# A change to a kernel

A Trainium2 kernel in raw Bass for eight cores. Each change is traced through the code before it is run; then its result is given, and at the end why.

## The inputs

From the reference program:

~~~python
D_MODEL = 1024
BATCH = 4
SEQ = 4096
DEPTH = 1
MEM_LEN = 256
FOX_HEAD_DIM = 64
FOX_WIDTH = D_MODEL // 2
FOX_HEADS = FOX_WIDTH // FOX_HEAD_DIM
HGRN_KDIM = 128
HGRN_VDIM = 128
HGRN_WIDTH = D_MODEL - FOX_WIDTH
HGRN_HEADS = HGRN_WIDTH // HGRN_VDIM
IN_COLS = 3 * FOX_WIDTH + FOX_HEADS + 4 * HGRN_WIDTH
XATTN_HEADS = 4
XATTN_HEAD_DIM = D_MODEL // XATTN_HEADS
D_FF = 2816
CONV_WIDTH = 3
Q_BLOCK = 128
HGRN_CHUNK = 64
LN_EPS = 1e-5
RMS_EPS = 1e-6
ALPHA = (2.0 * DEPTH) ** 0.25
BETA = (8.0 * DEPTH) ** -0.25
def setup_inputs(seed: int = 0) -> dict:
    key = jax.random.key(seed)
    ks = jax.random.split(key, 24)
    f32 = jnp.float32
    nrm = lambda k, shp, s: jax.random.normal(k, shp, f32) * s
    d_is = D_MODEL ** -0.5
    col_scale = jnp.concatenate([
        jnp.ones((2 * FOX_WIDTH,), f32), jnp.full((FOX_WIDTH,), BETA, f32),
        jnp.ones((FOX_HEADS + 2 * HGRN_WIDTH,), f32), jnp.full((HGRN_WIDTH,), BETA, f32),
        jnp.ones((HGRN_WIDTH,), f32)])
    kv_scale = jnp.concatenate([jnp.ones((D_MODEL,), f32), jnp.full((D_MODEL,), BETA, f32)])
    return {
        'x': nrm(ks[0], (BATCH, SEQ, D_MODEL), 1.0),
        'mem': nrm(ks[1], (BATCH, MEM_LEN, D_MODEL), 1.0),
        'w_in': nrm(ks[2], (DEPTH, D_MODEL, IN_COLS), d_is) * col_scale,
        'b_fox_f': jax.random.uniform(ks[3], (DEPTH, FOX_HEADS), f32, 1.0, 4.0),
        'hgrn_lb_logits': nrm(ks[4], (DEPTH + 1, HGRN_WIDTH), 0.5),
        'hgrn_norm_g': 1.0 + nrm(ks[5], (DEPTH, HGRN_WIDTH), 0.02),
        'w_out': nrm(ks[6], (DEPTH, D_MODEL, D_MODEL), d_is * BETA),
        'ln1_g': 1.0 + nrm(ks[7], (DEPTH, D_MODEL), 0.02),
        'ln1_b': nrm(ks[8], (DEPTH, D_MODEL), 0.02),
        'xa_wq': nrm(ks[9], (DEPTH, D_MODEL, D_MODEL), d_is),
        'xa_wkv': nrm(ks[10], (DEPTH, D_MODEL, 2 * D_MODEL), d_is) * kv_scale,
        'xa_wo': nrm(ks[11], (DEPTH, D_MODEL, D_MODEL), d_is * BETA),
        'ln2_g': 1.0 + nrm(ks[12], (DEPTH, D_MODEL), 0.02),
        'ln2_b': nrm(ks[13], (DEPTH, D_MODEL), 0.02),
        'ffn_w_up': nrm(ks[14], (DEPTH, D_MODEL, 2 * D_FF), d_is),
        'ffn_conv_w': nrm(ks[15], (DEPTH, CONV_WIDTH, 2 * D_FF), CONV_WIDTH ** -0.5),
        'ffn_conv_b': nrm(ks[16], (DEPTH, 2 * D_FF), 0.02),
        'ffn_w_down': nrm(ks[17], (DEPTH, D_FF, D_MODEL), D_FF ** -0.5 * BETA),
        'ln3_g': 1.0 + nrm(ks[18], (DEPTH, D_MODEL), 0.02),
        'ln3_b': nrm(ks[19], (DEPTH, D_MODEL), 0.02),
    }
~~~

## The kernel

This version passes the check below. Parts that the changes do not touch are left out, as marked.

~~~python
from contextlib import ExitStack
import numpy as np
import concourse.bass as bass
import concourse.mybir as mybir
from concourse.bass_utils import run_bass_kernel_spmd
F32 = mybir.dt.float32
BF16 = mybir.dt.bfloat16
AF = mybir.ActivationFunctionType
ALU = mybir.AluOpType
D = 1024
NCH = 8
TCTX = 4096
SEG = 514
TP = 4 * SEG
# ... lines 15 to 35 left out
        self.sem, self.by, self.start, self.of = sem, by, start, of
        self.n, self.at, self.known = start, {}, False
    def __call__(self, *event):
        self.n += self.by
        self.at[event] = self.n
        return self.sem, self.by
    def past(self, *event):
        return self.sem, (self.at[event] if self.known else 1)
class Ring:
    def __init__(self, banks):
        self.banks, self.n, self.left, self.of = banks, 0, {}, {}
    def next(self, drained, *event, tag=None):
        i = self.banks[self.n % len(self.banks)]
        self.n += 1
        before = self.left.get(i)
        self.left[i] = (drained, event)
        self.of[event if tag is None else (tag, *event)] = i
        return i, before
# ... lines 54 to 69 left out
def build_program():
    nc = bass.Bass("TRN2", target_bir_lowering=False)
    dt_in = lambda n, sh: nc.dram_tensor(n, sh, F32, kind="ExternalInput").ap()
# ... lines 73 to 76 left out
    memP = dt_in("memP", [128, NCH * 256])
    wslab = dt_in("wslab", [68, 128, D])
# ... lines 79 to 90 left out
    with ExitStack() as es:
        uid = [0]
        def T(n, sh, dt, stack=es):
            uid[0] += 1
            return stack.enter_context(nc.sbuf_tensor("sb%d_%s" % (uid[0], n), sh, dt))
        spare = {"engine": [], "pool": [], "sp": []}
        def signals(names, of="engine"):
            out = []
            for n in names.split():
                if spare[of]:
                    sem, start = spare[of].pop(0)
                else:
                    uid[0] += 1
                    sem, start = es.enter_context(nc.semaphore("s%d_%s" % (uid[0], n))), 0
                out.append(Signal(sem, 1 if of == "engine" else 16, start, of))
            return out
        def stage(sigs, rings, pe, act, dve, pool, sp):
            run(nc, sigs, rings, pe, act, dve, pool, sp)
            for s in sigs:
                spare[s.of].append((s.sem, s.n))
        ps = [es.enter_context(nc.psum_tensor("ps%d" % i, [128, 512], F32)) for i in range(8)]
        pb = [p.bitcast(BF16) for p in ps]
        pp = T("pp", [128, PP_N], F32)
        cst = T("cst", [128, C_N], BF16)
        ones_v = T("ones_v", [128, 128], BF16)
        ones_1 = T("ones_1", [128, 128], BF16)
        lbt = T("lbt", [128, 16], F32)
        nbf = T("nbf", [128, 1], F32)
        ident = cst[:, C_ID:C_ID + 128]
        Ah = T("Ah", [128, NCH, 8], BF16)
        A = T("A", [128, NCH, TP], BF16)
        BASE = nc.sbuf_base - NCH * TP * 2
# ... lines 123 to 143 stand in the diff
                Qh = [M("Qh%d" % i, [128, 8], BF16) for i in range(2)]
                wff = M("wff", [128, NCH, 96], BF16)
                sel = M("sel", [96, 1024], BF16)
# ... lines 147 to 168 left out
                qr = M("qr", [128, 512], F32)
# ... lines 170 to 179 left out
                sth = M("sth", [128, 2], BF16)
                osb = M("osb", [128, 512], F32)
                osq = M("osq", [128, 512], BF16)
# ... lines 183 to 205 stand in the diff
                    return 8 * (n % 4) + 8
                STEPS = [(n, s) for n in range(16) for s in range(n_steps(n))]
                FIRST = {n: t for t, (n, s) in reversed(list(enumerate(STEPS)))}
# ... lines 209 to 212 left out
                def do(t, *phase):
                    plan.setdefault(t, []).append(phase)
                def fill(t, hold, *phase):
                    while True:
                        free = [b for b in busy if all(t + hold <= t0 or t >= t1 for t0, t1 in busy[b])]
                        if free:
                            b = min(free, key=lambda b: max([t1 for t0, t1 in busy[b] if t1 <= t], default=-100))
                            busy[b].append((t, t + hold))
                            bank_of[phase] = b
                            do(t, *phase)
                            return t
                        t += 1
                gates_at, f_end, drain, lg_at = {}, {}, {}, {}
                for n in range(16):
# ... lines 227 to 238 left out
                    for i, ph in enumerate(todo):
# ... lines 240 to 247 left out
                        if ph[0] == "gate":
                            gates_at[ph[1]] = t
                            do(t + 2, "scan", ph[1])
                            do(t + 3, "split", ph[1])
                            if ph[1] % 2:
                                do(t + 4, "own", ph[1])
                        elif ph == ("turn", b):
                            do(t + 2, "wq", j)
                        elif ph == ("f", n, 0):
                            f0_at = t
                        elif ph == ("f", n, 1):
                            f_at = t + 1
                        elif ph == ("g", n):
                            do(t + 2, "lg", n)
                            lg_at[n] = t + 2
                            if n < 15:
# ... lines 264 to 270 stand in the diff
                    if n:
                        assert bundle_end <= FIRST[n] + 1, (n, bundle_end, FIRST[n])
                    f_end[n] = f_at
                on = {}
                def put(t, *phase):
                    on[phase] = t
                    do(t, *phase)
                    return t
                def behind(t, *phase):
                    return max(t, on.get(phase, -100) + 1)
# ... lines 281 to 329 left out
                    t = fill(FIRST[n] + n_steps(n) + 2, 1, "ot", n)
                    do(t + 1, "ot_d", n)
                for n in range(1, 16):
                    assert drain["f", n, 0] > max(on["kd", n - 1], on["ktl", n - 1]), (n, drain["f", n, 0], on["kd", n - 1], on["ktl", n - 1])
                    assert drain["qr", n] > on["qe", n - 1], (n, drain["qr", n], on["qe", n - 1])
                    if n > 1:
                        assert drain["vi", n, 0, 0] > max(on["o", n - 2], on["ho", n - 2])
                        assert drain["g", n] > on["mixed", n - 2] and lg_at[n] > on["comb", n - 2]
                    assert on["comb", n] > lg_at[n] and on["qt", n] > drain["qr", n], n
                for p in range(4):
                    t = FIRST[4 * p + 3] + 6
                    do(t - 2, "mh", p)
                    t = fill(t, 1, "hs", p)
                    do(t, "hs_o", p)
                    do(t + 1, "hs_d", p)
                    do(t + 2, "hx", p)
                    t = fill(t + 4, 1, "hv", p)
# ... lines 347 to 355 stand in the diff
                def bank(*phase):
                    return ps[bank_of[phase]]
                left = {}
                def take(e, phase, drained, *event):
                    b = bank_of[phase]
                    before = left.get(b)
                    left[b] = (drained, event)
                    if before:
                        e.wait_ge(*before[0].past(*before[1]))
                    return ps[b]
                def go(e, phases, t):
                    for ph in plan.get(t, ()):
                        if ph[0] in phases:
                            phases[ph[0]](e, *ph[1:])
# ... lines 370 to 372 left out
                def pool_load(e, n, k):
                    e.wait_ge(*(g_ps.past(n - 1) if k else f_ps.past(n - 1, 0)))
                    e.dma_start(out=flat(xb[k]), in_=xP[2 * (n % 4) + k]).then_inc(*x_in[k](n))
                def pool_load_p(e, p):
                    if p >= 2:
                        e.wait_ge(*proj_ps.past("vi", 4 * (p - 2) + 3, 1, 1))
# ... lines 379 to 384 stand in the diff
                def pool_mh(e, p):
                    if p == 0:
                        e.wait_ge(*ckd.past(6))
# ... lines 388 to 398 left out
                def pool_keys(e, n):
# ... lines 400 to 409 left out
                def pool_states(e, n, k):
                    a, b = ((1, 5), (5, 9), (9, 10))[k]
                    e.wait_ge(*state.past(n, (3, 7, 8)[k]))
                    if k == 0 and n:
                        e.wait_ge(*o_ps.past(n - 1))
                        e.wait_ge(*ho_ps.past(n - 1))
                    e.tensor_copy(out=Sbf[:, a:b, :], in_=Sal[:, a:b, :]).then_inc(*state_b(n, k))
                def pool_mixed(e, n):
                    p, j = n // 4, n % 4
                    e.wait_ge(*gained.past(n))
                    e.tensor_tensor(out=A[:, 4 + p, SEG * j + 2:SEG * j + SEG], in0=osb[:], in1=gf[n % 2][:],
                                    op=ALU.mult).then_inc(*mixed(n))
                def pool(e):
                    e.dma_start(out=flat(wff), in_=wffP).then_inc(*wff_in())
                    e.dma_start(out=flat(xb[0]), in_=xP[0]).then_inc(*x_in[0](0))
                    e.dma_start(out=flat(WA[0]), in_=winA[0]).then_inc(*wa_in[0](0))
                    e.dma_start(out=flat(WB[0]), in_=winB[0]).then_inc(*wb_in[0](0))
                    e.dma_start(out=cst[:], in_=cst_d).then_inc(*cst_in())
                    e.dma_start(out=flat(xb[1]), in_=xP[1]).then_inc(*x_in[1](0))
                    e.dma_start(out=flat(xh), in_=xhP).then_inc(*xh_in())
# ... lines 430 to 436 stand in the diff
                    e.wait_ge(*w_out_in.past())
                def pe_scores(e, t):
                    n, s = STEPS[t]
# ... lines 440 to 447 left out
                    if p == 0 and s == 8 * j + 4:
                        e.wait_ge(*split.past("F2", j))
                        if j == 0:
                            e.wait_ge(*sel_in.past())
                    i = [0, 0]
                    for x in range(2):
                        i[x], before = sring.next(p_exp, t, x)
                        if before:
                            e.wait_ge(*before[0].past(*before[1]))
                    for x in range(2):
# ... lines 458 to 460 left out
                        if not diag:
                            mm.then_inc(*s_ps(t, x))
                    if diag:
                        for x in range(2):
                            h = 2 * p + x
                            e.matmul(ps[i[x]][:, 0:512 - off], sel[:, 128 * h:128 * h + 128], F2[j][:, off:512], start=False, stop=False)
                            e.matmul(ps[i[x]][:, 0:128], ident, cst[:, C_TRI:C_TRI + 128], start=False, stop=True).then_inc(*s_ps(t, x))
                def pe_values(e, t):
# ... lines 469 to 471 left out
                    first = 8 * j + 4
# ... lines 473 to 476 left out
                    if s >= 8 * j:
                        e.wait_ge(*proj.past("vi", n, (s - 8 * j) // 4, s % 4 // 2))
                    for x in range(2):
                        e.wait_ge(*p_exp.past(t, x))
# ... lines 481 to 486 left out
                        mm.then_inc(*pv(t, x))
# ... lines 488 to 524 left out
                    mm.then_inc(*proj_ps("vi", n, k, half))
# ... lines 526 to 591 left out
                    e.transpose(pb[bank_of["ht", p]][:, 0:8], Onh[:], ident[0:8, 0:8]).then_inc(*ht_ps(p))
# ... lines 593 to 634 left out
                def pe_halo_out(e, n):
                    pt = take(e, ("ho", n), hfin, "o", n)
                    e.wait_ge(*hsd.past(n))
                    e.wait_ge(*state_b.past(n, 0))
                    e.wait_ge(*qtd.past("e", n))
                    e.matmul(pt[:, 0:2], vt[n % 2][64:128, 3, :], sth[64:128, :], start=True, stop=False)
                    e.matmul(pt[:, 0:2], Sbf[:, 1, :], qe[:, 0:2], start=False, stop=True).then_inc(*ho_ps(n))
                def pe_out(e, n):
                    pt = take(e, ("o", n), o_sb, n)
                    e.wait_ge(*scd.past(n))
                    e.wait_ge(*state_b.past(n, 2))
# ... lines 646 to 651 left out
                                      stop=True, skip_group_check=True)
                    mm.then_inc(*o_ps(n))
                def pe_squares(e, n):
# ... lines 655 to 660 stand in the diff
                def pe(e):
                    left.clear()
                    phases = {"gate": pe_gate, "turn": pe_decays_turned, "k": pe_key, "vi": pe_value, "f": pe_forget, "q": pe_query,
# ... lines 664 to 670 stand in the diff
                        go(e, phases, t)
                        if 0 <= t < len(STEPS):
                            pe_values(e, t)
                def act_exps(e, t):
# ... lines 675 to 679 left out
                    for x in range(2):
                        no = 2 * t + x
                        if no >= NPT:
                            e.wait_ge(*pv.past((no - NPT) // 2, (no - NPT) % 2))
                        e.wait_ge(*s_ps.past(t, x))
                        e.activation(out=PT[no % NPT][:, 0:512 - off], in_=ps[sring.of.get((t, x), 0)][:, 0:512 - off], func=AF.Exp,
                                     scale=0.125, bias=Bk[j][:, kt, 2 * p + x:2 * p + x + 1]).then_inc(*p_exp(t, x))
# ... lines 687 to 714 left out
                def act_ends(e, n):
                    e.wait_ge(*cumd.past(n))
                    if n >= 2:
                        e.wait_ge(*state.past(n - 2, 9))
# ... lines 719 to 743 left out
                    e.activation(out=kdT[:].rearrange("p t n -> p (t n)"), in_=pb[bank_of["T", n]][:, :], func=AF.Copy).then_inc(*kdT_sb(n))
# ... lines 745 to 771 left out
                def act(e):
                    e.wait_ge(*pp_in.past())
                    e.activation(out=lbt[:, 8:16], in_=pp[:, PP_LBL:PP_LBL + 8], func=AF.Exp).then_inc(*lbexp())
                    phases = {"gate_d": act_gate, "wq": act_wq, "s1": act_s1, "s2": act_s2, "s3": act_s3, "s4": act_s4, "ends": act_ends,
# ... lines 776 to 868 left out
                    e.tensor_copy(out=vt[n % 2][:, t:t + 2, :], in_=src[:, :, 1, :]).then_inc(*proj("vi", n, k, half))
# ... lines 870 to 885 left out
                    e.tensor_copy(out=qr[:], in_=bank("qr", n)[:, :]).then_inc(*q_sb(n))
# ... lines 887 to 972 left out
                        e.tensor_tensor(out=sth[64:128, :], in0=bank("st", n, 2)[64:128, 256:258], in1=cst[64:128, C_HH:C_HH + 2],
                                        op=ALU.mult).then_inc(*hsd(n))
# ... lines 975 to 977 left out
                    e.tensor_copy(out=oh[:, p, 2 * j:2 * j + 2], in_=bank("ho", n)[:, 0:2]).then_inc(*hfin("o", n))
# ... lines 979 to 988 left out
                def dve_gain(e, n):
                    h = n // 4
                    e.wait_ge(*eu.past(n))
                    e.wait_ge(*o_sq.past(n))
                    e.scalar_tensor_tensor(out=osb[:], in0=osb[:], scalar=pp[:, PP_NG + h:PP_NG + h + 1], in1=lm[:], op0=ALU.mult,
                                           op1=ALU.mult).then_inc(*gained(n))
                def dve_scale(e, n):
                    p, j = n // 4, n % 4
                    for x in range(2):
                        if p == 0 and x == 0:
                            e.wait_ge(*wqd.past(j))
                        e.wait_ge(*pv.past(FIRST[n] + 8 * j + 3, x))
# ... lines 1001 to 1003 left out
                def dve_norm(e, n):
                    for x in range(2):
                        e.wait_ge(*pv.past(FIRST[n] + n_steps(n) - 1, x))
# ... lines 1007 to 1017 left out
                def dve_out_turned(e, n):
                    p, j = n // 4, n % 4
                    e.wait_ge(*ot_ps.past(n))
                    e.tensor_copy(out=A[:, p, SEG * j + 2:SEG * j + SEG], in_=pb[bank_of["ot", n]][:, 0:512]).then_inc(*ot_sb(n))
                def dve_halo_scores(e, p):
                    e.wait_ge(*mh_d.past(p, 1))
                    e.wait_ge(*hs_ps.past(p, 1))
                    e.scalar_tensor_tensor(out=Mh[:], in0=bank("hs", p)[:, 0:448].rearrange("p (x k q) -> p x k q", x=2, q=8), scalar=0.125,
                                           in1=Mh[:], op0=ALU.mult, op1=ALU.add).then_inc(*sh_d(p))
                def dve_halo_norm(e, p):
                    o = bank("hv", p)[0:8, 0:130].rearrange("p (x n) -> p x n", x=2)
                    e.wait_ge(*hv_ps.past(p))
# ... lines 1030 to 1034 left out
                    e.reciprocal(out=rch[:], in_=rch[:]).then_inc(*hnorm("inv", p))
                    e.wait_ge(*hnorm.past("inv", p))
                    e.tensor_tensor(out=Onh[:].rearrange("p (x n) -> p x n", x=2), in0=o[:, :, 0:64],
                                    in1=rch[:].unsqueeze(2).broadcast_to([8, 2, 64]), op=ALU.mult).then_inc(*hnorm("o", p))
# ... lines 1039 to 1044 stand in the diff
                    e.wait_ge(*hfin_a.past("l"))
                    e.wait_ge(*hfin_a.past("lg"))
                    e.scalar_tensor_tensor(out=qh[:], in0=qh[:], scalar=-0.5, in1=lh[:], op0=ALU.mult, op1=ALU.subtract).then_inc(*comb("h"))
                    e.tensor_tensor(out=oh[:], in0=oh[:], in1=gh[:], op=ALU.mult).then_inc(*hfin("g"))
                    e.wait_ge(*eu.past("h"))
                    e.wait_ge(*hfin.past("g"))
# ... lines 1051 to 1053 left out
                    d.then_inc(*hfin("A"))
                def dve(e):
# ... lines 1056 to 1073 left out
                    e.wait_ge(*misc.past("oml"))
                    e.tensor_scalar(out=lbt[:, 8:12], in0=lbt[:, 4:8], scalar1=-1.0, scalar2=None, op0=ALU.mult).then_inc(*misc("noml"))
                    phases = {"scan": dve_cumulate, "split": dve_gate_split, "own": dve_own, "turn_d": dve_decays_turned, "k_d": dve_key,
                              "vi_d": dve_value, "q_d": dve_query, "f_d": dve_forget, "qr_d": dve_query_r, "g_d": dve_out_gate,
# ... lines 1078 to 1084 stand in the diff
                            if s == n_steps(n) - 1:
                                dve_norm(e, n)
                            if s == 8 * (n % 4) + 3:
                                dve_scale(e, n)
                        go(e, phases, t)
                stage(sg + sp_s + po_s, [sring, ring], pe, act, dve, pool, sp)
        def post(A, W):
            QB5 = [(411 * b, 411 if b < 4 else TP - 411 * 4) for b in range(5)]
# ... lines 1093 to 1099 left out
            def outs(j):
                return min(411, TP - 2 - 411 * j)
            def at(n, sh, dt, offset):
                uid[0] += 1
                return nc.alloc_sbuf_tensor_at("at%d_%s" % (uid[0], n), sh, dt, offset=offset)
# ... lines 1105 to 1114 stand in the diff
            yo = [at("yo%d" % i, [128, D], F32, o_x + 4096 * (3 + i)) for i in range(2)]
            xo = [at("xo%d" % i, [128, D], F32, o_x + 4096 * (5 + i)) for i in range(2)]
            o_r = o_x + 32896
            xin = [at("xin%d" % i, [128, D], F32, o_r + 4096 * i) for i in range(2)]
            y = [at("y%d" % i, [128, D], F32, o_r + 8192 + 4096 * i) for i in range(2)]
            xb = [at("xb%d" % i, [128, D], BF16, o_r + 16384 + 2048 * i) for i in range(2)]
            QX = at("QX", [128, 2, TP], BF16, o_r)
            PX = at("PX", [128, 2, TP], BF16, o_r + 8224)
            rd = [at("rd%d" % i, [128, 412], F32, o_r + 16448 + 1664 * i) for i in range(2)]
            TA = [at("TA%d" % i, [128, 412], F32, o_r + (3328 * i if i < 2 else 8192)) for i in range(3)]
            TG = [at("TG%d" % i, [128, 412], F32, o_r + (3328 * i if i < 2 else 8192) + 1664) for i in range(3)]
            o_w = o_r + 20480
            WU = [at("WU%d" % i, [128, NCH, 128], BF16, o_w + 2048 * i) for i in range(4)]
            gb = at("gb", [128, 2, D], F32, o_w + 8192)
            junk = at("junk", [128, D], BF16, o_w + 16384)
            st = [at("st%d" % i, [128, 8], F32, o_w + 18432 + 32 * i) for i in range(2)]
# ... lines 1131 to 1150 stand in the diff
            def sp(e):
                e.dma_start(out=gb[:], in_=lnp[0:2, :].partition_broadcast(128)).then_inc(*gb_in(0))
                for t in range(NT):
                    r0, n = rows(t)
                    if t >= 2:
                        e.wait_ge(*res.past(0, t - 2, 1))
                    e.dma_start(out=xin[t % 2][0:n, :], in_=xn_d[r0:r0 + n, :]).then_inc(*x_in[t % 2](t))
                e.wait_ge(*xn.past(0, NT - 1))
                e.dma_start(out=gb[:], in_=lnp[2:4, :].partition_broadcast(128)).then_inc(*gb_in(1))
                for t in range(1, NT):
# ... lines 1161 to 1163 left out
                    e.wait_ge(*xn.past(1, t))
# ... lines 1165 to 1169 left out
                for t in range(16):
                    if t >= 3:
                        e.wait_ge(*res.past(2, t - 3, 1))
                    e.dma_start(out=xo_in[t % 3][:], in_=x2s[128 * t:128 * t + 128, :]).then_inc(*x2_in[t % 3](t))
                    if t >= 2:
                        e.wait_ge(*xn.past(2, t - 2))
                        e.dma_start(out=out[128 * (t - 2):128 * (t - 1), :], in_=xo[t % 2][:]).then_inc(*out_s[t % 2](t - 2))
                for t in range(14, 16):
                    e.wait_ge(*xn.past(2, t))
                    e.dma_start(out=out[128 * t:128 * (t + 1), :], in_=xo[t % 2][:]).then_inc(*out_s[t % 2](t))
# ... lines 1180 to 1196 stand in the diff
                            for br in range(2):
                                n = 24 + 2 * (i + 1) + br
                                wait_slab_used(e, n - 4)
                                e.dma_start(out=WU[n % 4][:].rearrange("p c n -> p (c n)"),
                                            in_=wslab[n]).then_inc(*slab_in[n % 4](n))
                        if j == 2:
                            e.wait_ge(*y_ps.past(1, NT - 1, 1))
                            e.dma_start(out=WD[:, i, :], in_=w_down[128 * i:128 * (i + 1), :]).then_inc(*wd_in(i))
                        m = outs(j)
                        k = (5 * i + j) % 3
                        if j == 0:
                            if 1 <= i < NT:
                                e.wait_ge(*x2_out[i % 4].past(i))
                            if i < NT:
                                e.wait_ge(*cast.past(1, i))
                            elif i < 21:
                                e.wait_ge(*y_ps.past(1, NT - 1, 1))
                            else:
                                e.wait_ge(*s_ps.past(3, 1, 4))
                        e.wait_ge(*conv0.past(i, j, 0))
# ... lines 1217 to 1236 stand in the diff
                    if before:
                        e.wait_ge(*before[0].past(*before[1]))
                    n = rows(t)[1] if ln < 2 else 128
                    for c in range(nk):
# ... lines 1241 to 1245 left out
                        mm = e.matmul(ps[i][0:n, :], lhsT, wgt[:, c, half * 512:(half + 1) * 512],
                                      start=(c == 0), stop=(c == nk - 1))
                    mm.then_inc(*y_ps(ln, t, half))
            def pe_turn(e, ln, t):
                r0, n = rows(t)
                if t >= 2:
                    e.wait_ge(*xt.past(ln, t - 2))
                e.wait_ge(*cast.past(ln, t))
                for c in range(NCH):
                    mm = e.transpose(turned[t % 2][:, c * 128:c * 128 + n], xb[t % 2][0:n, c * 128:(c + 1) * 128], ident[0:n, 0:n])
                mm.then_inc(*t_ps(ln, t))
            def pe_q(e, h, dc, b):
                n = 16 + 2 * h + dc
                c0, w = QB5[b]
                e.wait_ge(*slab_in[n % 4].past(n))
                i, before = ring.next(q_sb, h, dc, b, tag="q")
                if before:
                    e.wait_ge(*before[0].past(*before[1]))
                if h == 0:
                    e.wait_ge(*xt.past(0, last_tile(c0 + w - 1)))
                for c in range(NCH):
                    mm = e.matmul(ps[i][:, 0:w], WU[n % 4][:, c, :], XT[:, c, c0:c0 + w], start=(c == 0), stop=(c == NCH - 1))
                mm.then_inc(*q_ps(h, dc, b))
            def pe_scores(e, h):
                for b, (c0, w) in enumerate(QB5):
                    e.wait_ge(*q_sb.past(h, 1, b))
                    for mt in range(2):
                        i, before = ring.next(p_exp, h, mt, b, tag="s")
                        if before:
                            e.wait_ge(*before[0].past(*before[1]))
# ... lines 1276 to 1278 left out
                        mm.then_inc(*s_ps(h, mt, b))
            def pe_values(e, h):
                for b, (c0, w) in enumerate(QB5):
                    e.wait_ge(*p_exp.past(h, 1, b))
                    i, before = ring.next(d_inv, "ln", h, b, tag="d")
                    if before:
                        e.wait_ge(*before[0].past(*before[1]))
                    for mt in range(2):
                        mm = e.matmul(ps[i][:, 0:w], ones_1[:], PX[:, mt, c0:c0 + w], start=(mt == 0), stop=(mt == 1))
                    mm.then_inc(*d_ps(h, b))
                    for dv in range(2):
                        i, before = ring.next(o_sb, h, b, dv, tag="o")
                        if before:
                            e.wait_ge(*before[0].past(*before[1]))
# ... lines 1293 to 1295 left out
                        mm.then_inc(*o_ps(h, b, dv))
            def pe_up(e, i, j):
                w = outs(j) + 2
                if i == 0:
                    e.wait_ge(*xt.past(1, last_tile(411 * j + w - 1)))
                for br in range(2):
                    n = 24 + 2 * i + br
                    if j == 0:
                        e.wait_ge(*slab_in[n % 4].past(n))
                    k, before = ring.next(conv0, i, j, br, tag="u")
                    if before:
                        e.wait_ge(*before[0].past(*before[1]))
                    for c in range(NCH):
                        mm = e.matmul(ps[k][:, 0:w], WU[n % 4][:, c, :], XT[:, c, 411 * j:411 * j + w], start=(c == 0),
                                      stop=(c == NCH - 1))
                    mm.then_inc(*u_ps(i, j, br))
            def pe(e):
                for t in range(NT):
# ... lines 1314 to 1330 stand in the diff
                        for dc, b in q_order:
                            pe_q(e, h + 1, dc, b)
                    pe_values(e, h)
                    if h < 3:
                        pe_scores(e, h + 1)
                e.wait_ge(*wo_in.past())
                for t in range(NT):
                    if t:
                        e.wait_ge(*o_sb.past(3, min(4, (cols(t).stop - 1) // 411), 1))
                    else:
                        e.wait_ge(*o_sb.past("halo"))
# ... lines 1342 to 1349 left out
                e.wait_ge(*wd_in.past(NFT - 1))
# ... lines 1351 to 1355 left out
            def act_stat(e, ln, t):
# ... lines 1357 to 1359 left out
                e.wait_ge(*nmean.past(ln, t))
                if (ln, t) != (0, 0):
                    e.wait_ge(*stat.past("rs", ln, t - 1) if t else stat.past("rs", ln - 1, 15 if ln == 3 else NT - 1))
                e.activation(out=junk[0:n, :], in_=yb[0:n, :], func=AF.Square, bias=s[0:n, 2:3],
                             accum_out=s[0:n, 3:4]).then_inc(*stat("sq", ln, t))
                e.wait_ge(*stat.past("sq", ln, t))
                e.activation(out=s[0:n, 4:5], in_=s[0:n, 3:4], func=AF.Ln, bias=LN_EPS, scale=1.0 / D).then_inc(*stat("ln", ln, t))
                e.wait_ge(*stat.past("ln", ln, t))
                e.activation(out=s[0:n, 5:6], in_=s[0:n, 4:5], func=AF.Exp, scale=-0.5).then_inc(*stat("rs", ln, t))
            def act_cast(e, ln, t):
                n = rows(t)[1]
                if t >= 2:
                    e.wait_ge(*t_ps.past(ln, t - 2))
                e.wait_ge(*xn.past(ln, t))
                e.activation(out=xb[t % 2][0:n, :], in_=X1[t][0:n, :], func=AF.Copy).then_inc(*cast(ln, t))
            def act_turned(e, ln, t):
                n = rows(t)[1]
                e.wait_ge(*t_ps.past(ln, t))
                src = turned[t % 2][:].rearrange("p (c n) -> p c n", n=128)[:, :, 0:n]
                if t:
                    e.activation(out=XT[:, :, cols(t)], in_=src, func=AF.Copy).then_inc(*xt(ln, t))
# ... lines 1381 to 1384 left out
                else:
                    e.activation(out=XT[:, :, 0:2], in_=src[:, :, 0:2], func=AF.Copy)
                e.activation(out=dst[:, :, 1:4, 0:2], in_=src[:, :, 2:8].rearrange("p c (j q) -> p c j q", q=2),
                             func=AF.Copy).then_inc(*xt(ln, t))
            def act_norm(e, ln):
                for t in range(NT):
                    act_stat(e, ln, t)
                    if t >= 1:
# ... lines 1393 to 1411 stand in the diff
                        e.wait_ge(*s_ps.past(h, mt, b))
                        if h:
                            e.wait_ge(*o_ps.past(h - 1, b, 1))
                        e.activation(out=PX[:, mt, c0:c0 + w], in_=ps[ring.of.get(("s", h, mt, b), 0)][:, 0:w], func=AF.Exp,
                                     scale=1.0 / 16.0).then_inc(*p_exp(h, mt, b))
            def act_denominators(e, h):
                for b, (c0, w) in enumerate(QB5):
                    k = 5 * h + b
                    e.wait_ge(*d_ps.past(h, b))
                    if k >= 2:
                        e.wait_ge(*o_sb.past((k - 2) // 5, (k - 2) % 5, 1))
                    e.activation(out=rd[k % 2][:, 0:w], in_=ps[ring.of.get(("d", "ln", h, b), 0)][:, 0:w],
                                 func=AF.Ln).then_inc(*d_inv("ln", h, b))
                    e.wait_ge(*d_inv.past("ln", h, b))
                    e.activation(out=rd[k % 2][:, 0:w], in_=rd[k % 2][:, 0:w], func=AF.Exp, scale=-1.0).then_inc(*d_inv("exp", h, b))
            def act_tap(e, i, j, br):
# ... lines 1428 to 1432 left out
                elif j == 2:
                    e.wait_ge(*gmul.past(1, NT - 1))
# ... lines 1435 to 1560 left out
def _host_inputs(x, mem, w_in, b_fox_f, hgrn_lb_logits, hgrn_norm_g, w_out, ln1_g, ln1_b, xa_wq, xa_wkv, xa_wo,
# ... lines 1562 to 1598 left out
    wslab = np.concatenate([slabs(f(xa_wkv)[0]), slabs(f(xa_wq)[0]), up])
# ... lines 1600 to 1605 left out
    for core in range(8):
# ... lines 1607 to 1609 left out
        xh = xc[qpos]
        xn = np.concatenate([xh] + [xc[1024 * j + 512:1024 * j + 1024] for j in range(4)])
# ... lines 1612 to 1620 left out
def kernel(**inputs):
    in_maps = _host_inputs(**inputs)
    nc = build_program()
    res = run_bass_kernel_spmd(nc, in_maps, core_ids=list(range(8)))
# ... lines 1625 to 1631 left out
~~~

## The check

Each version is built for the chip and then run in the instruction-level simulator with its race detector on. The run must end, and the outputs must be finite and agree with the reference within bounds. A version can fail by a data race, a semaphore race, a deadlock, NaN or inf, wrong values, a read of memory that it has not written, or a refusal by the build. The simulator fills memory that was never written with NaN and refuses most reads of bytes that still belong to an earlier tile.

## Change 1, to the kernel above

~~~diff
--- before.py
+++ after.py
@@ -123,21 +123,25 @@
         TOP = nc.sbuf_usable_end // 64 * 64
         SLOT = 2064 * 2
         W = nc.alloc_sbuf_tensor_at("W", [128, NCH, D], BF16, offset=TOP - 5 * SLOT)
+        KmT = nc.alloc_sbuf_tensor_at("KmT", [128, NCH, 256], BF16, offset=TOP - SLOT)
+        Vm = nc.alloc_sbuf_tensor_at("Vm", [128, 2, D], BF16, offset=BASE + NCH * TP * 2)
         def mix():
             with ExitStack() as es_m:
                 def at(n, sh, dt, offset):
                     uid[0] += 1
                     return nc.alloc_sbuf_tensor_at("at%d_%s" % (uid[0], n), sh, dt, offset=(offset + 31) // 32 * 32)
                 M = lambda n, sh, dt: T(n, sh, dt, es_m)
+                def flat(t):
+                    return t[:].rearrange("p c n -> p (c n)")
                 xb = [at("xb%d" % i, [128, NCH, 512], BF16, TOP - 5 * SLOT + 8192 * i) for i in range(2)]
                 cs = [at("cs%d" % i, [96, 512], F32, BASE + 3 * TP * 2 + 2048 * i) for i in range(2)]
                 spt = at("spt", [96, 512], F32, BASE + 7 * TP * 2)
                 rest = at("rest", [96, 512], F32, BASE + 7 * TP * 2 + 2048)
                 F = [at("F%d" % i, [96, 512], BF16, BASE + 6 * TP * 2 + 1024 * i) for i in range(2)]
                 G = at("G", [96, 512], BF16, BASE + 6 * TP * 2 + 2048)
-                xh = M("xh", [128, NCH, 8], BF16)
                 WA = [M("WA%d" % i, [128, NCH, 384], BF16) for i in range(2)]
                 WB = [M("WB%d" % i, [128, NCH, 512], BF16) for i in range(2)]
+                xh = M("xh", [128, NCH, 8], BF16)
                 KT = [M("KT%d" % i, [128, TCTX], BF16) for i in range(2)]
                 V1 = [M("V1_%d" % i, [128, 32, 2, 65], BF16) for i in range(2)]
                 QT = [M("QT%d" % i, [128, 512], BF16) for i in range(2)]
@@ -183,23 +187,27 @@
                 lm = M("lm", [128, 512], F32)
                 qh, gh, oh, lh = [M(n, [128, 4, 8], F32) for n in ("qh", "gh", "oh", "lh")]
                 ohq = M("ohq", [128, 4, 8], BF16)
+                free = [KT[0][:], V1[0][:].rearrange("p k x n -> p (k x n)"), flat(WA[0])[:, 2048:], flat(WB[0])[:, 2048:]]
+                memb = flat(WB[0])[:, 0:2048].rearrange("p (c n) -> p c n", n=256)
+                mslab = [f[:, 1024 * i:1024 * i + 1024] for f, m in zip(free, (4, 4, 1, 2)) for i in range(m)]
                 assert nc.sbuf_base <= TOP - 5 * SLOT, nc.sbuf_base - TOP + 5 * SLOT
                 sg = signals("lbexp misc init gate_ps gate_exp gate_log cums split t_ps ckd bkd wqd proj_ps proj s_ps p_exp pv scaled "
                              "rcp normed ot_ps ot_sb mh_d hs_ps sh_d ph_exp hv_ps hnorm ht_ps h_sb f_ps zed sig kfac cumd ends tails "
                              "tail_e kdec mids e_neg e_mid e_cum q_ps q_sb qtd ktld g_ps g_sb lgd kt_ps kdT_sb sc_ps scd st_ps "
-                             "state state_b hsd ho_ps o_ps o_sb o_sq ss_ps ssl comb eu gained mixed hfin hfin_a hp_ps hp_sb")
+                             "state state_b hsd ho_ps o_ps o_sb o_sq ss_ps ssl comb eu gained mixed hfin hfin_a hp_ps hp_sb m_ps m_sb")
                 (lbexp, misc, init, gate_ps, gate_exp, gate_log, cums, split, t_ps, ckd, bkd, wqd, proj_ps, proj, s_ps, p_exp, pv, scaled,
                  rcp, normed, ot_ps, ot_sb, mh_d, hs_ps, sh_d, ph_exp, hv_ps, hnorm, ht_ps, h_sb, f_ps, zed, sig, kfac, cumd, ends, tails,
                  tail_e, kdec, mids, e_neg, e_mid, e_cum, q_ps, q_sb, qtd, ktld, g_ps, g_sb, lgd, kt_ps, kdT_sb, sc_ps, scd, st_ps, state,
-                 state_b, hsd, ho_ps, o_ps, o_sb, o_sq, ss_ps, ssl, comb, eu, gained, mixed, hfin, hfin_a, hp_ps, hp_sb) = sg
+                 state_b, hsd, ho_ps, o_ps, o_sb, o_sq, ss_ps, ssl, comb, eu, gained, mixed, hfin, hfin_a, hp_ps, hp_sb,
+                 m_ps, m_sb) = sg
                 sp_s = signals("pp_in hmask_in", "sp")
                 pp_in, hmask_in = sp_s
-                po_s = signals("cst_in x_in0 x_in1 xh_in wa_in0 wa_in1 wb_in0 wb_in1 wff_in sel_in w_out_in", "pool")
+                po_s = signals("cst_in x_in0 x_in1 xh_in wa_in0 wa_in1 wb_in0 wb_in1 wff_in sel_in w_out_in "
+                               "m_in0 m_in1 m_in2 m_in3 m_in4 m_in5 m_in6 m_in7", "pool")
                 cst_in, x_in, xh_in, wa_in, wb_in, wff_in, sel_in, w_out_in = (po_s[0], po_s[1:3], po_s[3], po_s[4:6], po_s[6:8], po_s[8],
                                                                                po_s[9], po_s[10])
+                m_in = po_s[11:19]
                 sring, ring = Ring([0, 1, 2, 3]), Ring([])
-                def flat(t):
-                    return t[:].rearrange("p c n -> p (c n)")
                 def chunks(t):
                     return t.rearrange("p (c s) -> p c s", s=64)
                 def n_steps(n):
@@ -264,7 +272,7 @@
                                 do(f0_at + 1, "load", n + 1, 0)
                                 do(t + 1, "load", n + 1, 1)
                             else:
-                                do(t + 1, "load_w")
+                                do(t + 9, "load_w")
                             if j == 0 and p < 3:
                                 do(t + 14, "load_p", p + 1)
                     bundle_end = t + 1
@@ -347,9 +355,18 @@
                     do(t + 1, "hv_d", p)
                     t = fill(t + 2, 1, "ht", p)
                     do(t + 1, "ht_d", p)
+                for k in range(3):
+                    do(FIRST[13] + 4 + 8 * k, "load_m", (0, 4, 8)[k], (4, 8, 11)[k])
+                t = FIRST[15]
+                for k in range(8):
+                    t = fill(t, 1, "m", k)
+                    do(t + 1, "m_d", k)
+                    if k < 3:
+                        do(t + 1, "load_m", 11 + 2 * k, min(13 + 2 * k, 16))
+                    t += 2
                 t = max(plan) + 1
                 do(t, "fin")
-                FILLS = ("gate", "turn", "k", "vi", "q", "f", "hp", "qr", "g", "T", "sc", "st", "o", "ss", "ot", "hs", "hv", "ht", "ho")
+                FILLS = ("gate", "turn", "k", "vi", "q", "f", "hp", "qr", "g", "T", "sc", "st", "o", "ss", "ot", "hs", "hv", "ht", "ho", "m")
                 for t in plan:
                     plan[t] = sorted(plan[t], key=lambda ph: 2 if ph[0] in ("st_o", "hs_o") else 1 if ph[0] in FILLS else 0)
                 TICKS = range(min(plan), max(plan) + 1)
@@ -379,6 +396,16 @@
                         e.wait_ge(*g_ps.past(4 * (p - 2) + 3))
                     e.dma_start(out=flat(WA[p % 2]), in_=winA[p]).then_inc(*wa_in[p % 2](p))
                     e.dma_start(out=flat(WB[p % 2]), in_=winB[p]).then_inc(*wb_in[p % 2](p))
+                def pool_load_m(e, first, end):
+                    if first == 0:
+                        e.wait_ge(*g_ps.past(11))
+                        e.wait_ge(*pv.past(FIRST[12] - 1, 1))
+                        e.wait_ge(*hv_ps.past(2))
+                        e.dma_start(out=memb.rearrange("p c n -> p (c n)"), in_=memP).then_inc(*m_in[0]("mem"))
+                    for n in range(first, end):
+                        if n >= 11 and n % 2:
+                            e.wait_ge(*m_ps.past((n - 11) // 2))
+                        e.dma_start(out=mslab[n % 11], in_=wslab[n]).then_inc(*m_in[n // 2](n))
                 def pool_load_w(e):
                     e.wait_ge(*g_ps.past(15))
                     e.dma_start(out=flat(W), in_=w_outP).then_inc(*w_out_in())
@@ -430,7 +457,7 @@
                     e.dma_start(out=sel[:], in_=selP).then_inc(*sel_in())
                     for i in range(2):
                         e.memset(V1[i][:, :, :, 64:65], 1.0).then_inc(*init(i))
-                    phases = {"load": pool_load, "load_p": pool_load_p, "load_w": pool_load_w, "mh": pool_mh, "kf": pool_keys,
+                    phases = {"load": pool_load, "load_p": pool_load_p, "load_m": pool_load_m, "load_w": pool_load_w, "mh": pool_mh, "kf": pool_keys,
                               "kd": pool_keys_decayed, "sb": pool_states, "mixed": pool_mixed}
                     for t in TICKS:
                         go(e, phases, t)
@@ -655,6 +682,21 @@
                     pt = take(e, ("ss", n), ssl, n)
                     e.wait_ge(*o_sq.past(n))
                     e.matmul(pt[:, :], ones_v[:], osq[:]).then_inc(*ss_ps(n))
+                def pe_memory(e, k):
+                    pt = take(e, ("m", k), m_sb, k)
+                    e.wait_ge(*m_in[k].past(2 * k + 1))
+                    for i in range(2):
+                        w = mslab[(2 * k + i) % 11].rearrange("p (c n) -> p c n", n=128)
+                        if k < 4:
+                            for c in range(NCH):
+                                mm = e.matmul(pt[:, 256 * i:256 * i + 256], w[:, c, :], memb[:, c, :], start=(c == 0),
+                                              stop=(c == NCH - 1))
+                        else:
+                            for m in range(2):
+                                for c in range(NCH):
+                                    mm = e.matmul(pt[:, 256 * m + 128 * i:256 * m + 128 * i + 128], memb[:, c, 128 * m:128 * m + 128],
+                                                  w[:, c, :], start=(c == 0), stop=(c == NCH - 1))
+                    mm.then_inc(*m_ps(k))
                 def pe_final(e):
                     e.wait_ge(*hfin.past("q"))
                     e.matmul(ps[0][:, 0:32], ones_v[:], ohq[:].rearrange("p h q -> p (h q)")).then_inc(*ss_ps("h"))
@@ -664,7 +706,7 @@
                               "qr": pe_query_r, "g": pe_out_gate, "hp": pe_halo_projections, "ot": pe_out_turned, "hs": pe_halo_scores,
                               "hs_o": pe_halo_scores_odd, "hv": pe_halo_values, "ht": pe_halo_turned, "T": pe_keys_turned,
                               "sc": pe_chunk_scores, "st": pe_sums, "st_o": pe_sums_odd, "ho": pe_halo_out, "o": pe_out,
-                              "ss": pe_squares, "fin": pe_final}
+                              "ss": pe_squares, "m": pe_memory, "fin": pe_final}
                     for t in TICKS:
                         if 0 <= t + 1 < len(STEPS):
                             pe_scores(e, t + 1)
@@ -1039,6 +1081,14 @@
                 def dve_halo_turned(e, p):
                     e.wait_ge(*ht_ps.past(p))
                     e.tensor_copy(out=Ah[:, p, :], in_=pb[bank_of["ht", p]][:, 0:8]).then_inc(*h_sb(p))
+                def dve_memory(e, k):
+                    e.wait_ge(*m_ps.past(k))
+                    if k < 4:
+                        e.tensor_copy(out=KmT[:, 2 * k:2 * k + 2, :],
+                                      in_=bank("m", k)[:, :].rearrange("p (i n) -> p i n", i=2)).then_inc(*m_sb(k))
+                    else:
+                        e.tensor_copy(out=Vm[:, :, 256 * (k - 4):256 * (k - 3)],
+                                      in_=bank("m", k)[:, :].rearrange("p (m n) -> p m n", m=2)).then_inc(*m_sb(k))
                 def dve_final(e):
                     e.wait_ge(*hfin.past("o", 15))
                     e.tensor_tensor(out=ohq[:], in0=oh[:], in1=oh[:], op=ALU.mult).then_inc(*hfin("q"))
@@ -1078,7 +1128,8 @@
                               "hp_d": dve_halo_projections, "sum": dve_sum, "tails": dve_tails, "mids": dve_mids, "ktl": dve_ktl,
                               "qt": dve_qt, "qe": dve_qe, "sc_d": dve_chunk_scores, "st_d": dve_states, "ho_d": dve_halo_out,
                               "o_d": dve_out, "comb": dve_combine, "gain": dve_gain, "ot_d": dve_out_turned, "hs_d": dve_halo_scores,
-                              "hv_d": dve_halo_norm, "ht_d": dve_halo_turned, "fin": dve_final}
+                              "hv_d": dve_halo_norm, "ht_d": dve_halo_turned, "m_d": dve_memory,
+                              "fin": dve_final}
                     for t in TICKS:
                         if 0 < t <= len(STEPS):
                             n, s = STEPS[t - 1]
@@ -1105,10 +1156,7 @@
             o_h = TOP - 22 * SLOT
             H = at("H", [128, NFT, SLOT // 2], BF16, o_h)
             X1 = [at("X1_%d" % t, [128, D], F32, o_h + SLOT * t) for t in range(NT)]
-            KmT = at("KmT", [128, NCH, 256], BF16, o_h + SLOT * 21)
             WD = at("WD", [128, NFT, D], BF16, BASE)
-            Vm = at("Vm", [128, 2, D], BF16, BASE + 32896)
-            memb = at("memb", [128, NCH, 256], BF16, BASE + 32896 + 4096)
             o_x = BASE + 45056
             XT = at("XT", [128, NCH, TP], BF16, o_x)
             xo_in = [at("xo_in%d" % i, [128, D], F32, o_x + 4096 * i) for i in range(3)]
@@ -1131,20 +1179,18 @@
             assert o_w + 18496 <= o_h
             ident = cst[:, C_ID:C_ID + 128]
             turned = [pb[6], pb[7]]
-            sg = signals("m_ps m_sb y_ps res nmean gmul xn stat cast t_ps xt q_ps q_sb s_ps p_exp d_ps d_inv o_ps o_sb "
+            sg = signals("y_ps res nmean gmul xn stat cast t_ps xt q_ps q_sb s_ps p_exp d_ps d_inv o_ps o_sb "
                          "u_ps tap conv1 conv0 silu gated")
-            (m_ps, m_sb, y_ps, res, nmean, gmul, xn, stat, cast, t_ps, xt, q_ps, q_sb, s_ps, p_exp, d_ps, d_inv, o_ps, o_sb,
+            (y_ps, res, nmean, gmul, xn, stat, cast, t_ps, xt, q_ps, q_sb, s_ps, p_exp, d_ps, d_inv, o_ps, o_sb,
              u_ps, tap, conv1, conv0, silu, gated) = sg
             sp_s = signals("x_in0 x_in1 x2_out0 x2_out1 x2_out2 x2_out3 gb_in xo_in0 xo_in1 xo_in2 out0 out1", "sp")
             x_in, x2_out, gb_in, x2_in, out_s = sp_s[0:2], sp_s[2:6], sp_s[6], sp_s[7:10], sp_s[10:12]
-            po_s = signals("mem_in wo_in slab0 slab1 slab2 slab3 wd_in", "pool")
-            mem_in, wo_in, slab_in, wd_in = po_s[0], po_s[1], po_s[2:6], po_s[6]
+            po_s = signals("wo_in slab0 slab1 slab2 slab3 wd_in", "pool")
+            wo_in, slab_in, wd_in = po_s[0], po_s[1:5], po_s[5]
             ring = Ring([0, 1, 2, 3, 4, 5])
             q_order = [(dc, b) for dc in range(2) for b in range(4)] + [(0, 4), (1, 4)]
             def wait_slab_used(e, n):
-                if n < 16:
-                    e.wait_ge(*m_ps.past(n))
-                elif n < 24:
+                if n < 24:
                     e.wait_ge(*q_ps.past((n - 16) // 2, n % 2, 4))
                 else:
                     e.wait_ge(*u_ps.past((n - 24) // 2, 4, n % 2))
@@ -1180,17 +1226,13 @@
                 for t in range(14, 16):
                     e.wait_ge(*out_s[t % 2].past(t))
             def pool(e):
-                e.dma_start(out=memb[:].rearrange("p c n -> p (c n)"), in_=memP).then_inc(*mem_in())
-                for n in range(24):
-                    if n >= 4:
+                for n in range(16, 28):
+                    if n >= 20:
                         wait_slab_used(e, n - 4)
                     e.dma_start(out=WU[n % 4][:].rearrange("p c n -> p (c n)"), in_=wslab[n]).then_inc(*slab_in[n % 4](n))
-                    if n == 16:
+                    if n == 19:
                         e.wait_ge(*y_ps.past(0, NT - 1, 1))
                         e.dma_start(out=W[:].rearrange("p c n -> p (c n)"), in_=woP).then_inc(*wo_in())
-                for n in range(24, 28):
-                    wait_slab_used(e, n - 4)
-                    e.dma_start(out=WU[n % 4][:].rearrange("p c n -> p (c n)"), in_=wslab[n]).then_inc(*slab_in[n % 4](n))
                 for i in range(NFT):
                     for j in range(5):
                         if j == 0 and i >= 1 and i + 1 < NFT:
@@ -1217,20 +1259,6 @@
                         e.wait_ge(*silu.past(i, j))
                         e.tensor_tensor(out=H[:, i, 411 * j:411 * j + m], in0=TG[k][:, 0:m], in1=TA[k][:, 0:m],
                                         op=ALU.mult).then_inc(*gated(i, j))
-            def pe_memory(e, n):
-                e.wait_ge(*slab_in[n % 4].past(n))
-                i, before = ring.next(m_sb, n)
-                if before:
-                    e.wait_ge(*before[0].past(*before[1]))
-                if n < 8:
-                    for c in range(NCH):
-                        mm = e.matmul(ps[i][:, 0:256], WU[n % 4][:, c, :], memb[:, c, :], start=(c == 0), stop=(c == NCH - 1))
-                else:
-                    for mt in range(2):
-                        for c in range(NCH):
-                            mm = e.matmul(ps[i][:, mt * 128:(mt + 1) * 128], memb[:, c, mt * 128:(mt + 1) * 128],
-                                          WU[n % 4][:, c, :], start=(c == 0), stop=(c == NCH - 1))
-                mm.then_inc(*m_ps(n))
             def pe_rows(e, ln, t, nk, src, wgt):
                 for half in range(2):
                     i, before = ring.next(res, ln, t, half, tag="y")
@@ -1314,17 +1342,12 @@
                     pe_rows(e, 0, t, NCH, A, W)
                     if t >= 2:
                         pe_turn(e, 0, t - 2)
-                    if t == 0:
-                        e.wait_ge(*mem_in.past())
-                    if t < 16:
-                        pe_memory(e, t)
                 for k, (dc, b) in enumerate(q_order):
                     pe_q(e, 0, dc, b)
                     if k == 1:
                         pe_turn(e, 0, NT - 2)
                     if k == 4:
                         pe_turn(e, 0, NT - 1)
-                e.wait_ge(*m_sb.past(15))
                 pe_scores(e, 0)
                 for h in range(4):
                     if h < 3:
@@ -1393,19 +1416,9 @@
                         act_cast(e, ln, t - 1)
                     if t >= 2:
                         act_turned(e, ln, t - 2)
-                    if ln == 0 and 1 <= t < 17:
-                        act_memory(e, t - 1)
                 act_cast(e, ln, NT - 1)
                 act_turned(e, ln, NT - 2)
                 act_turned(e, ln, NT - 1)
-            def act_memory(e, n):
-                i = ring.of.get((n,), 0)
-                e.wait_ge(*m_ps.past(n))
-                if n < 8:
-                    e.activation(out=KmT[:, n, :], in_=ps[i][:, 0:256], func=AF.Copy).then_inc(*m_sb(n))
-                else:
-                    e.activation(out=Vm[:, :, (n - 8) * 128:(n - 7) * 128],
-                                 in_=ps[i][:, 0:256].rearrange("p (m n) -> p m n", m=2), func=AF.Copy).then_inc(*m_sb(n))
             def act_scores(e, h):
                 for b, (c0, w) in enumerate(QB5):
                     for mt in range(2):
~~~

### Trace

1. Hunks in order.
 - Addresses: KmT at `TOP - SLOT`, Vm at `BASE + NCH * TP * 2`; `flat` moves up; xh is allocated after WA and WB.
 - `free`, `memb`, `mslab` alias KT[0], V1[0], WA[0], WB[0]; new signals m_ps, m_sb, m_in0..7.
 - `load_w` goes from t+1 to t+9.
 - New plan entries load_m, m, m_d, with "m" in FILLS.
 - New pool_load_m, pe_memory, dve_memory and table entries.
 - post: KmT, Vm, memb, mem_in, pe_memory, act_memory and the m_sb(15) wait go; slab loads run n = 16..27.

2. Do the fixed addresses collide? SLOT is 4128, so W starts at TOP-20640 and holds 8*1024*2 = 16384 bytes, ending at TOP-4256. xb[0] and xb[1] fill the same 16384 bytes. KmT is 8*256*2 = 4096 bytes from TOP-4128 to TOP-32, clear of both. `assert nc.sbuf_base <= TOP - 5 * SLOT` keeps stack tensors below. In post this is the old `o_h + SLOT * 21`, the same address.

3. Vm starts at the stack position just after A and takes 2*1024*2 = 4096 bytes. The first stack tensor in mix is now WA[0], 8*384*2 = 6144 bytes. Vm therefore covers elements 0..2047 of WA[0], and the slab there is `flat(WA[0])[:, 2048:]`, elements 2048..3071. The old order would have put xh (128 bytes) under Vm. Moving xh leaves the size total unchanged.

4. Slab slots: KT[0] has 4096 elements (slots 0-3), V1[0] has 32*2*65 = 4160 (slots 4-7), WA[0] upper is slot 8, WB[0] upper 2048 gives 9 and 10. memb is WB[0][0:2048] = 8*256. No two overlap. `flat` is defined before these lines, and `free` inside `fill` is a local of that function.

5. Are the old contents dead when load_m first writes? It is planned at FIRST[13]+4. n_steps gives 8, 16, 24, 32 per group, so FIRST[12] = 240 and FIRST[13] = 248; ticks are 252, 260, 268. The waits are `g_ps.past(11)`, `pv.past(FIRST[12] - 1, 1)` and `hv_ps.past(2)`. pv(239,1) is the last values matmul of group 2. The Trainium skill's TensorE page says matmuls start and complete in program order, so pv(239,1) covers every earlier PE read: scores from KT[0], values from V1[0], projections from WA[0] and WB[0], since `bundle_end <= FIRST[n] + 1` puts bundle 11 by tick 209. Group 3 uses index 1. hv(2), planned from FIRST[11]+6 = 214 on, is waited for as well.
 The DVE copies into KT[0] and V1[0] and the earlier weight DMAs are behind those PE reads; `proj.past("vi", ...)` in pe_values is one such wait. The halo projection lines are left out, but pv(239,1) is past any bundle place.

6. Semaphores. m_in[0] takes mem, slab 0 and slab 1: 48. `m_in[k].past(2 * k + 1)` asks 48 for k=0 and 32 for the others, always the full sum. The DMA page warns that an intermediate count proves nothing when DMAs share a semaphore; no intermediate value is waited on. m_in[5] gets slab 10 from the tick-268 load and slab 11 later, again with one wait at 32. memb is covered for k>0 because PE waited on m_in[0] at k=0 and k rises with t.

7. Slot reuse. n=11 goes to slot 0 after m_ps(0), which read slabs 0 and 1; n=12 to slot 1, behind the same wait. n=13 and 14 go to slots 2 and 3 after m_ps(1). n=15 goes to slot 4 after `m_ps.past((15 - 11) // 2)` = m_ps(2), which read 4 and 5. The first DMA into each slot is behind m_in, then m_ps. All reuse is ordered.

8. Can pool and PE lock? m(0) is at 288 or later, and steps of at least 2 follow. Slab 11 is issued one tick after m(0) and needed by m(5); slab 13 after m(1), needed by m(6); slab 15 after m(2), needed by m(7). Slabs 8-10 are issued at 268. Each load waits only on an earlier tick's matmul. load_w still waits for g_ps(15), so the later tick removes no guard on xb.

9. Banks. `fill(t, 1, "m", k)` reserves one tick; m_d is at t+1. A next occupant at t+1 waits for m_sb(k) through `left`. Could DVE before m_d in tick t+1 need PE's tick t+1? The printed DVE step there handles STEPS[t], whose pv is from PE tick t; printed drains are one tick after their fills. "ot", "hs", "hv" and "ht" use the same hold of 1. Some planning lines are left out, so slack around "st" and "o" holds is not fully visible; the printed pattern shows no backward edge.

10. Matmul shapes. k<4: w[:, c, :] is [128,128], memb [128,256], output 256 columns at 256*i; two groups fill 512 fp32, one bank. Each start clears bits, not data (PSUM page), and each group finishes before the next begins. For k=3, i=1, n=7 and the copy goes to KmT[:, 6:8, :]. For k>=4 the output is 256*m + 128*i; k=7, i=1 is n=15, landing in Vm columns 768+128 = 896..1023, as the old (n-8)*128 gives. DVE reads PSUM and writes bf16 to SBUF, which is legal. DMAs casting F32 to BF16 are issued from Pool, as casts need.

11. Vm writes of k=4..7 hit WA[0] lower. m_d waits m_ps(k), behind all group-2 matmuls on PE; slot 8 lies above. Closed.

12. post: who orders KmT and Vm now? A and W cross from mix in the same way: pool ends mix with `e.wait_ge(*w_out_in.past())`, and post has no wait on mix signals. The lines of `run` are left out, but that crossing needs a boundary, and the DVE copies fall before it.

13. Did the m_sb(15) wait guard something else, such as PX over y and xb? pe_scores(0) comes after the whole q_order, whose b=4 entries wait `xt.past(0, last_tile(...))` = tile 16. That ACT event is later than the old m_sb(15), so the guard is stronger.

14. Slab loop in post: 16..19 load at once; at n=19 pool waits y_ps(0,16,1), then reloads W. Those rows need no slab, so no cycle. n=20 waits q_ps(0,0,4), n=24 waits q_ps(2,0,4), n=27 waits q_ps(3... corrected in step 15. WD over Vm still waits y_ps(1,NT-1,1).

15. Correction to 14: n=24 passes n-4 = 20, h=2, dc=0; n=27 passes 23, h=3, dc=1. All exist. The six pool signals match `po_s[0], po_s[1:5], po_s[5]`, and 19 names in mix match slice 11:19.

16. Forecast: no fault was found. The riskiest access is the DMA of memory and slabs over group 2's KT, V1 and weights, closed by `e.wait_ge(*pv.past(FIRST[12] - 1, 1))`. The remaining doubt is bank timing in unprinted planning lines. The version is expected to pass.

Verdict before the run: it passes the check (chance of passing: 84 in 100).

### Result

The version passed the check. It also gave the right result on a Trainium2 chip.

## Why change 1 passed

A near version read memory that it had not written, or went out of bounds:

~~~text
RuntimeError: Attempt to read data for sbuf tensor at214_KmT_14294 (id: 125) accessed memory that's potentially conflicting with
  - at99_KmT_53 (line 130, 
~~~

From that version to this one:

~~~diff
--- before.py
+++ after.py
@@ -124,4 +124,6 @@
         SLOT = 2064 * 2
         W = nc.alloc_sbuf_tensor_at("W", [128, NCH, D], BF16, offset=TOP - 5 * SLOT)
+        KmT = nc.alloc_sbuf_tensor_at("KmT", [128, NCH, 256], BF16, offset=TOP - SLOT)
+        Vm = nc.alloc_sbuf_tensor_at("Vm", [128, 2, D], BF16, offset=BASE + NCH * TP * 2)
         def mix():
             with ExitStack() as es_m:
@@ -189,6 +191,4 @@
                 memb = flat(WB[0])[:, 0:2048].rearrange("p (c n) -> p c n", n=256)
                 mslab = [f[:, 1024 * i:1024 * i + 1024] for f, m in zip(free, (4, 4, 1, 2)) for i in range(m)]
-                KmT = at("KmT", [128, NCH, 256], BF16, TOP - SLOT)
-                Vm = at("Vm", [128, 2, D], BF16, BASE + NCH * TP * 2)
                 assert nc.sbuf_base <= TOP - 5 * SLOT, nc.sbuf_base - TOP + 5 * SLOT
                 sg = signals("lbexp misc init gate_ps gate_exp gate_log cums split t_ps ckd bkd wqd proj_ps proj s_ps p_exp pv scaled "
@@ -1157,7 +1157,5 @@
             H = at("H", [128, NFT, SLOT // 2], BF16, o_h)
             X1 = [at("X1_%d" % t, [128, D], F32, o_h + SLOT * t) for t in range(NT)]
-            KmT = at("KmT", [128, NCH, 256], BF16, o_h + SLOT * 21)
             WD = at("WD", [128, NFT, D], BF16, BASE)
-            Vm = at("Vm", [128, 2, D], BF16, BASE + 32896)
             o_x = BASE + 45056
             XT = at("XT", [128, NCH, TP], BF16, o_x)
~~~

The result most easily breaks where KmT and Vm pass from `mix` to `post`. This change has DVE write them in `mix`, while the PE matmuls of `post` read them. The lines that keep this right are the two `nc.alloc_sbuf_tensor_at` calls placed before `def mix()`, so writer and readers share one tensor object.

The near version allocated KmT twice. `at("KmT", ..., TOP - SLOT)` stood in `mix`, and `at("KmT", ..., o_h + SLOT * 21)` stood in `post`. With `o_h = TOP - 22 * SLOT` both are the same bytes. Its message says that a read of `at214_KmT_14294` meets bytes that conflict with `at99_KmT_53`: data written under one tensor and read under another. The rule comes from the message and the stated check, which refuses a read of bytes still belonging to an earlier tile.

Vm had the same double allocation: `BASE + NCH * TP * 2` and `BASE + 32896` are equal, since 8 * 2056 * 2 = 32896. That it would have been refused next is likely, not run. The bytes agree, so a chip would likely have read them correctly; the near version on a chip is not run.

The loads over group 2's buffers hold through `pv.past(FIRST[12] - 1, 1)`, `g_ps.past(11)` and `hv_ps.past(2)`.

The trace in hindsight. The forecast was right. Step 5 places hv(2) from tick 214 on, but 214 is the earliest tick of hs(2); `fill(t + 4, 1, "hv", p)` puts hv(2) at 218 or later, and `hv_ps.past(2)` covers it either way. Step 5 decided it by closing the overwrite of KT, V1, WA and WB; its ticks 252, 260 and 268 recount. The risk that the near version met was never asked as a question of names. Step 2 came nearest, but compared only "the same address", and step 12 treated only order.

Steps resting on left-out lines: 5 (halo projections), 9 (bank planning), 12 (`run`) and 13 (`last_tile`). The pass settles for the simulator's run that no deadlock or race was reported and that the stage boundary orders the copies before the reads; the chip run also gave right values.

To carry over. When a change moves the writing of a buffer into an earlier stage, check that the later stage reads it through the same tensor object; an equal address under a second allocation was refused by this simulator.
